# A change to a kernel

A Trainium2 kernel in Tile. Each change is traced through the code before it is run; then its result is given, and at the end why.

## The inputs

From the reference program:

~~~python
D_MODEL = 1024
BATCH = 1
SEQ = 512
DEPTH = 1
GRID_W = 64
CTX_LEN = 256
N_MIXERS = 2
N_A_LAYERS = (DEPTH + N_MIXERS - 1) // N_MIXERS
N_B_LAYERS = DEPTH // N_MIXERS
POOL_WINDOWS = (2, 4, 8, 16)
POOL_GROUPS = 4
POOL_GROUP_DIM = D_MODEL // POOL_GROUPS
NA_HEADS = 16
NA_HEAD_DIM = D_MODEL // NA_HEADS
WIN_H = 8
WIN_W = 16
COL_BAND = 2 * WIN_W
D_FF = 2816
CONV_W = 3
ADA_CHUNKS = 6
EPS = 1e-6
NEG_INF = -1e30
DEPTH_2 = 2
CHUNK = 64
Q_BLOCK = 128
N_HEADS = 16
HEAD_DIM = 64
D_ATT = N_HEADS * HEAD_DIM
SSM_GROUP = 16
D_SSM = D_MODEL
N_GROUPS = D_SSM // SSM_GROUP
STATE = 64
_FF_RAW = -(-8 * D_MODEL // 3)
D_FF_2 = -(-_FF_RAW // 256) * 256
N_FOX = (DEPTH_2 + 1) // 2
N_S5 = DEPTH_2 // 2
DT_MIN = 1e-3
DT_MAX = 1e-1
_drawn_inputs = setup_inputs
def setup_inputs(seed=0):
    out = dict(first_inputs(seed))
    for name, value in second_inputs(seed + 1).items():
        if name != "x":
            out[name + "_2"] = value
    return out
def setup_inputs(seed=0):
    import zlib
    import numpy as np
    out = dict(_drawn_inputs(seed))
    spreads = {}
    factors = {'ffn_conv_b': 3.846,
     'fox_q_gain_2': 4.061,
     'fox_k_gain_2': 4.102,
     's5_lam_re_2': 200.0,
     'mix_post_gain_2': 2.757,
     'ffn_post_gain_2': 3.717,
     's5_log_dt_2': 37.28,
     's5_lam_im_2': 34.456,
     's5_b_re_2': 48.048,
     's5_b_im_2': 48.224,
     's5_c_re_2': 48.864,
     's5_c_im_2': 48.12}
    for name, (base, spread) in spreads.items():
        noise = np.random.default_rng([zlib.crc32(name.encode()), seed]).standard_normal(out[name].shape)
        drawn = base * np.exp(spread * noise) if base else spread * noise
        out[name] = jnp.asarray(drawn.astype(out[name].dtype))
    for name, factor in factors.items():
        out[name] = (out[name] * factor).astype(out[name].dtype)
    return out
~~~

## The kernel

This version passes the check below. Parts that the changes do not touch are left out, as marked.

~~~python
from contextlib import ExitStack
import numpy as np
import concourse.bass as bass
import concourse.tile as tile
from concourse import mybir
from concourse._compat import with_exitstack
F32 = mybir.dt.float32
F32R = mybir.dt.float32r
I32 = mybir.dt.int32
AF = mybir.ActivationFunctionType
ALU = mybir.AluOpType
PSUM = bass.MemoryType.PSUM
S = 512
D = 1024
KD = 8
FF = 2816
EPS = 1e-6
PARTS = (5, 6, 5, 6)
NW = 8
RAW = 3
NSLOT = 51
HALF = 256
_COLS = {}
_n = 0
for _name, _w in (("c", 8), ("ada_b", 48), ("mix_pre", 8), ("mix_post", 8), ("ffn_pre", 8),
# ... lines 26 to 30 left out
NCOLS = _n
class Weights:
    def __init__(self, k, units):
        self.k, self.units = k, units
        self.nd = self.np = self.ng = self.freed = 0
        self.raw, self.ready = [], []
        self.limit = len(units)
    def dma(self):
        while self.nd < min(len(self.units), self.limit) and self.nd - self.np < RAW:
            ap = self.units[self.nd]
            t = self.k.wp.tile([128, 1024], F32, name="raw", tag="raw", bufs=RAW)
            t = t[:, :ap.shape[1]]
# ... lines 43 to 57 stand in the diff
    def fill(self):
        while self.np < min(len(self.units), self.limit, self.freed + NW):
            self.prep()
    def get(self):
        assert self.ready, "weights not ready"
        self.ng += 1
        return self.ready.pop(0)
    def retire(self, n):
        self.freed += n
        assert self.freed <= self.ng
        self.fill()
class Kern:
    def __init__(self, ctx, tc, a):
        self.tc, self.nc, self.a, self.ctx = tc, tc.nc, a, ctx
        nc = self.nc
        self.cp = ctx.enter_context(tc.tile_pool(name="cp", bufs=1))
        self.wp = ctx.enter_context(tc.tile_pool(name="wp", bufs=1))
        self.xp = ctx.enter_context(tc.tile_pool(name="xp", bufs=1))
        self.pp = ctx.enter_context(tc.tile_pool(name="pp", bufs=8, space=PSUM))
        self.sp = None
        self.dram = ctx.enter_context(tc.tile_pool(name="dr", bufs=1, space=bass.MemoryType.DRAM))
        self.bg = []
    def ps(self, name="ps"):
        return self.pp.tile([128, 512], F32, name=name, tag="ps", bufs=8)
    def s(self, name="s", dt=F32):
        return self.sp.tile([128, 512], dt, name=name, tag="s")
    def small(self, shape, name, dt=F32, bufs=2):
        return self.cp.tile(shape, dt, name=name, tag=name, bufs=bufs)
# ... lines 86 to 91 left out
    def cslice(self, name):
        o, w = _COLS[name]
        return self.cols[:, o:o + w]
    def mm3(self, out, lh, ll, rh, rl, start, stop):
        mm = self.nc.tensor.matmul
        mm(out, lh, rh, start=start, stop=False)
        mm(out, lh, rl, start=False, stop=False)
        mm(out, ll, rh, start=False, stop=stop)
    def split(self, src, hi, lo):
        self.nc.scalar.activation(hi, src, AF.Copy)
        self.nc.vector.tensor_tensor(lo, src, hi.bitcast(F32), op=ALU.subtract)
    def consts(self):
        nc = self.nc
        self.cols = self.cp.tile([128, NCOLS], F32, name="cols")
        nc.sync.dma_start(self.cols, self.a["cols"])
        self.ident = self.cp.tile([128, 128], F32, name="ident")
# ... lines 108 to 113 stand in the diff
            t = self.xp.tile([128, S], F32, name=f"x{k}")
            self.nc.sync.dma_start(t, self.a["x"][:, k, :])
            self.x.append(t)
    def sums(self, ps, ssq, tts):
        for t in tts:
            self.nc.tensor.matmul(ps[:, t:t + 1], ssq[:, t * 128:(t + 1) * 128], self.ones[:, 0:1],
                                  start=True, stop=True)
    def rsqrt(self, src, n, out, mean, eps):
        nc = self.nc
        nm = f"nr{n}"
        v = self.small([128, n], nm + "v")
        w = self.small([128, n], nm + "w")
        i = self.small([128, n], nm + "i", I32)
        ts, tt, stt = nc.vector.tensor_scalar, nc.vector.tensor_tensor, nc.vector.scalar_tensor_tensor
        th = [
            lambda: ts(v, src, mean, eps, op0=ALU.mult, op1=ALU.add),
            lambda: ts(w, src, 0.5 * mean, 0.5 * eps, op0=ALU.mult, op1=ALU.add),
            lambda: ts(i, v.bitcast(I32), 1, None, op0=ALU.logical_shift_right),
            lambda: ts(i, i, -1, 0x5F3759DF - 2 ** 31, op0=ALU.mult, op1=ALU.add),
        ]
        cur = i.bitcast(F32)
        for it in range(3):
            t = self.small([128, n], nm + f"t{it}")
            y = out if it == 2 else self.small([128, n], nm + f"y{it}")
            th += [
                lambda t=t, cur=cur: tt(t, cur, cur, op=ALU.mult),
                lambda t=t: tt(t, t, w, op=ALU.mult),
                lambda t=t, y=y, cur=cur: stt(y, t, 1.5, cur, op0=ALU.subtract, op1=ALU.mult),
            ]
            cur = y
        return th
    def bcast(self, ps, r, tts):
        for t in tts:
            self.nc.tensor.matmul(ps[:, t * 128:(t + 1) * 128], r[:, t:t + 1].to_broadcast([128, 128]),
                                  self.ident, start=True, stop=True)
    def boundary(self, fin, post, pre, nxt):
# ... lines 150 to 152 left out
        y = [self.s(f"y{m}") if fin.y is None else fin.y[m] for m in range(KD)]
        ssq = self.s("ssq")
        H = (slice(0, HALF), slice(HALF, S))
        def evac(m, h, ps):
            c = slice(0, S) if h is None else H[h]
            pc = slice(0, S) if h is None else slice(0, HALF)
            fin.evac(y[m], c, ps, pc)
# ... lines 160 to 162 left out
            q = self.s("sq")
            nc.scalar.activation(q[:, c], y[m][:, c], AF.Square)
            (nc.gpsimd if h is None else nc.vector).tensor_tensor(ssq[:, c], ssq[:, c], q[:, c], op=ALU.add)
        for m in range(KD - sk):
# ... lines 167 to 170 left out
            fin.retire(m)
# ... lines 172 to 177 left out
        sps = self.ps("sums")
        bps = self.ps("bc")
# ... lines 180 to 273 left out
        nxt.rs = rs
# ... lines 275 to 280 left out
class FFN:
# ... lines 282 to 285 left out
    def begin(self):
        k = self.k
        self.gu = [k.w.get() for _ in range(4)]
        self.gp = [k.ps("grp") for _ in range(4)]
# ... lines 290 to 292 left out
        for (wh, wl), p in zip(self.gu, self.gp):
# ... lines 294 to 297 left out
        for kk in range(KD):
            w = slice(kk * 128, (kk + 1) * 128)
            self.k.mm3(p, wu[0][:, w], wu[1][:, w], uh[kk], ul[kk], kk == 0, kk == KD - 1)
    def evac(self, m, pg, pv, quick):
        k, nc = self.k, self.k.nc
        h = k.s("h")
        if self.conv:
            acc = []
            for j, p in ((0, pg), (22, pv)):
                t = k.s("cv")
                nc.scalar.activation(t, p, AF.Identity, bias=k.col("conv_b", j + m),
                                     scale=k.col("conv_w", 44 + j + m))
# ... lines 310 to 334 left out
    def run(self):
# ... lines 336 to 338 left out
        for part, n in enumerate(PARTS):
# ... lines 340 to 346 left out
            for i, m in enumerate(ms):
# ... lines 348 to 353 left out
                for q in pend:
                    self.evac(*q, quick=(m == m0 - 1))
                    k.w.retire(2)
# ... lines 357 to 360 left out
            y = [k.s("yp") for _ in range(KD)] if part == 0 else self.y
            def yev(mm, p):
                if part == 0:
                    nc.scalar.activation(y[mm], p, AF.Copy)
                else:
                    nc.vector.tensor_tensor(y[mm], y[mm], p, op=ALU.add)
                k.w.retire(1)
            w0, w1 = k.w.get(), k.w.get()
            p0, p1 = k.ps("py"), k.ps("py")
            c = slice(0, S)
            t0 = [self.dthunk(w0, p0, j, c, n) for j in range(n)]
            t1 = [self.dthunk(w1, p1, j, c, n) for j in range(n)]
            for f in t0[:-1] + t1[:-1] + t0[-1:] + t1[-1:]:
                f()
            yev(0, p0)
            yev(1, p1)
            for mm in range(2, KD):
                w = k.w.get()
                p = k.ps("py")
                for j in range(n):
                    self.dthunk(w, p, j, c, n)()
                yev(mm, p)
# ... lines 383 to 385 left out
    def thunks(self, m, h, p):
        k = self.k
        if m not in self.fw:
            self.fw[m] = k.w.get()
        n = PARTS[-1]
        c = slice(0, S) if h is None else (slice(0, HALF), slice(HALF, S))[h]
        pc = slice(0, S) if h is None else slice(0, HALF)
        return [self.dthunk(self.fw[m], p[:, pc], j, c, n) for j in range(n)]
    def retire(self, m):
        if m < KD - self.skew:
            self.k.w.retire(1)
        elif m == KD - 1:
            self.k.w.retire(self.skew)
    def fin(self):
        return Fin(self)
class Fin:
    def __init__(self, f):
        self.f, self.skew, self.y = f, f.skew, f.y
    def psum(self, m):
        return self.f.k.ps()
    def thunks(self, m, h, p):
        return self.f.thunks(m, h, p)
    def retire(self, m):
        self.f.retire(m)
    def evac(self, y, c, ps, pc):
        self.f.k.nc.vector.tensor_tensor(y[:, c], y[:, c], ps[:, pc], op=ALU.add)
class Start:
    def __init__(self, k):
# ... lines 414 to 455 stand in the diff
        nc.vector.tensor_tensor(self.mods[:, c], self.dc[:, 0, c], self.dc[:, 1, c], op=ALU.add)
# ... lines 457 to 485 stand in the diff
        w = 2 << g
# ... lines 487 to 672 stand in the diff
            if i + 1 < KD:
                u1(i + 1)
            nc.vector.scalar_tensor_tensor(ul[i], xr[i], b, uh[i].bitcast(F32), op0=ALU.add, op1=ALU.subtract)
            nxt.group(i, None)
            if i == 3:
                k.w.limit = len(k.w.units)
                k.w.fill()
        k.bg += [lambda kk=kk: self.late(kk) for kk in range(9)]
        k.g2p = k.cp.tile([128, 8], F32, name="g2p")
    def late(self, n):
        k, nc = self.k, self.k.nc
        if n:
            self.dots(self.pc.pop(n - 1), 40 + n - 1)
        if n < 8:
            self.pc[n] = [k.s("ada5") for _ in range(2)]
            for i in range(2):
                nc.sync.dma_start(self.pc[n][i], k.a["ada_l"][n][:, i * 512:(i + 1) * 512])
        if n == 8:
            self.dcols(5, 8)
            nc.vector.tensor_tensor(k.g2p, self.mod(5), k.cslice("ffn_post"), op=ALU.mult)
class OutProj:
# ... lines 694 to 701 left out
    def mv(self, t, h):
        if not self.perm:
            return t if h is None else t[:, h * HALF:(h + 1) * HALF]
        if h is None:
            return t
        return t.rearrange("p (t j) -> p t j", t=8)[:, :, h * 32:(h + 1) * 32]
    def thunks(self, m, h, p, n=KD):
        if m not in self.w:
            self.w[m] = self.k.w.get()
        wh, wl = self.w[m]
        out = p if h is None else p[:, 0:HALF]
        def f(kk):
            ws = slice(kk * 128, (kk + 1) * 128)
            zh, zl = self.z[kk]
            self.k.mm3(out, wh[:, ws], wl[:, ws], self.mv(zh, h), self.mv(zl, h), kk == 0, kk == KD - 1)
        n0 = self.done.get(m, 0) if h is None else 0
        r = [lambda kk=kk: f(kk) for kk in range(n0, n)]
        if h is None:
            self.done[m] = n
        return r
    def retire(self, m):
        if m < KD - self.skew:
            self.k.w.retire(1)
        elif m == KD - 1:
            self.k.w.retire(self.skew)
    def evac(self, y, c, ps, pc):
        if self.perm:
            nj = (pc.stop - pc.start) // 8
# ... lines 730 to 734 left out
class Fox:
# ... lines 736 to 738 left out
    def begin(self):
        k = self.k
        self.gu = [k.w.get() for _ in range(4)]
        self.gp = [k.ps("grp") for _ in range(4)]
    def group(self, kk, h):
        uh, ul = self.u
        mm = self.k.nc.tensor.matmul
        for t in ((0, 1), (2, 3))[h] if h is not None else range(4):
            tc = slice(t * 128, (t + 1) * 128)
            for c in range(2):
                wh, wl = self.gu[2 * c + kk // 4]
# ... lines 750 to 756 left out
        for wh, wl in us:
# ... lines 758 to 764 left out
        for kk in range(KD):
# ... lines 766 to 774 left out
                p = k.ps("pc")
# ... lines 776 to 813 left out
    def qk_tr(self, pr):
# ... lines 815 to 817 left out
        for j in range(2):
# ... lines 819 to 822 left out
            hi, lo = k.s("qkh", F32R), k.s("qkl", F32R)
# ... lines 824 to 849 left out
        nc.scalar.activation(e, e, AF.Exp, scale=-1.0)
        nc.scalar.activation(l, e, AF.Ln, bias=k.ones[0:16, 0:1])
        nc.vector.tensor_tensor(z, z, l, op=ALU.subtract)
        on = k.s("fo")[0:16, :]
        nc.gpsimd.memset(on, 1.0)
        c = k.s("fc")[0:16, :]
        nc.vector.tensor_tensor_scan(c, on, z, 0.0, op0=ALU.mult, op1=ALU.add)
        nc.scalar.activation(e, c, AF.Copy, scale=-1.0)
# ... lines 858 to 864 left out
    SEG = ((0, 0, 128), (0, 128, 384), (1, 0, 384), (2, 0, 512))
# ... lines 866 to 879 left out
        self.bias[h] = b3
    def sc(self, h):
# ... lines 882 to 898 left out
        bias = self.bias.pop(h)
        for b in range(4):
# ... lines 901 to 903 left out
            nc.vector.tensor_tensor_reduce(out=s3[i][:, c0:c1], in0=p3[i][:, o:o + n], in1=bias[i][:, c0:c1],
                                           op0=ALU.add, op1=ALU.max, scale=1.0, scalar=-3.0e38,
                                           accum_out=mx[:, b:b + 1])
            nc.vector.tensor_scalar(nm[:, b:b + 1], mx[:, b:b + 1], -1.0, None, op0=ALU.mult)
            nc.scalar.activation(s3[i][:, c0:c1], s3[i][:, c0:c1], AF.Exp, bias=nm[:, b:b + 1],
                                 accum_out=rsum[:, b:b + 1])
# ... lines 910 to 915 left out
    def tr(self, h):
        k, nc = self.k, self.k.nc
        s3 = self.p.pop(h)
        ps = [k.ps("ptr") for _ in range(3)]
        pt = [k.s("pT") for _ in range(3)]
        for j in range(4):
            i, o = ((0, 0), (1, 0), (2, 0), (1, 384))[j]
            for b in range(j, 4):
                si, c0, _ = self.SEG[b]
# ... lines 925 to 968 left out
    def og_tr(self, g):
        k, nc = self.k, self.k.nc
        og = self.og.pop(g)
        for f in range(2):
# ... lines 973 to 976 left out
            hi, lo = k.s("ogh", F32R), k.s("ogl", F32R)
# ... lines 978 to 981 left out
        self.qr, self.qkT, self.v, self.ck, self.bias = {}, {}, {}, {}, {}
# ... lines 983 to 1010 left out
        for kind, i in (("q", 3), ("v", 1), ("q", 4), ("q", 5), ("g", 0), ("v", 2), ("q", 6), ("v", 3),
                        ("q", 7), ("g", 1), ("g", 2), ("g", 3)):
# ... lines 1013 to 1053 left out
class S5Prep:
# ... lines 1055 to 1063 left out
        self.st, self.bc = {}, {}
# ... lines 1065 to 1079 left out
    def init0(self):
# ... lines 1081 to 1104 left out
        nb = self.cst[:, 64:73, None].to_broadcast([128, 9, 32])
# ... lines 1106 to 1118 left out
        nc.scalar.activation(sn, sn, AF.Sin, scale=-1.0, bias=self.hpi)
# ... lines 1120 to 1126 left out
    def init2(self):
        k, nc = self.k, self.k.nc
        tt = nc.vector.tensor_tensor
# ... lines 1130 to 1134 left out
        tt(t[1], lre, lre, op=ALU.mult)
        tt(t[2], lim, lim, op=ALU.mult)
        tt(t[1], t[1], t[2], op=ALU.add)
        nc.vector.reciprocal(t[1], t[1])
        tt(t[2], nre, lre, op=ALU.mult)
        tt(t[3], aim, lim, op=ALU.mult)
        tt(t[2], t[2], t[3], op=ALU.add)
        tt(self.zr, t[2], t[1], op=ALU.mult)
        tt(t[2], aim, lre, op=ALU.mult)
        tt(t[3], nre, lim, op=ALU.mult)
        tt(t[2], t[2], t[3], op=ALU.subtract)
        tt(self.zi, t[2], t[1], op=ALU.mult)
    def elem(self, i):
# ... lines 1148 to 1154 left out
        ar, ai = wc[:, 0:256], wc[:, 256:512]
        bc = self.bc.pop(i)
# ... lines 1157 to 1168 left out
        cb = lambda x: f(x)[:, :, None, :].to_broadcast([128, 2, 9, 16])
        pw = lambda x: x.rearrange("p (n r) -> p r n", n=9)[:, p0:p0 + 2, :, None].to_broadcast([128, 2, 9, 16])
        v(q(cr), cb(cre), pw(self.pr), op=ALU.mult)
        v(q(t3), cb(cim), pw(self.pi), op=ALU.mult)
        v(cr, cr, t3, op=ALU.subtract)
        v(q(ci), cb(cre), pw(self.pi), op=ALU.mult)
        v(q(t3), cb(cim), pw(self.pr), op=ALU.mult)
# ... lines 1176 to 1180 left out
        g(q(ar), bb(br), n8(0), op=ALU.mult)
        g(q(t4), bb(bi), n8(1), op=ALU.mult)
        g(ar, ar, t4, op=ALU.subtract)
# ... lines 1184 to 1194 left out
    def mats(self, i):
# ... lines 1196 to 1201 left out
        for h in range(2):
            hr = slice(64 * h, 64 * h + 64)
            for ri, c in ((0, cr), (1, ci)):
                src = c[hr].rearrange("p (r x) -> p r x", r=2)[:, :, 16:144]
# ... lines 1206 to 1230 left out
class S5:
    def __init__(self, k, prep):
        self.k, self.prep = k, prep
    def begin(self):
        k = self.k
        self.gu = [k.w.get() for _ in range(4)]
        self.gp = [k.ps("grp") for _ in range(4)]
# ... lines 1238 to 1271 left out
    def sv(self, m):
# ... lines 1273 to 1286 left out
        tt, gt = nc.vector.tensor_tensor, nc.gpsimd.tensor_tensor
        ar, ai, br, bi = a[:, 0:256], a[:, 256:512], b[:, 0:256], b[:, 256:512]
        tt(ar, vr, c, op=ALU.mult)
        tt(br, vi, s, op=ALU.mult)
        tt(ai, vi, c, op=ALU.mult)
        tt(bi, vr, s, op=ALU.mult)
        tt(ar, ar, br, op=ALU.add)
        tt(ai, ai, bi, op=ALU.subtract)
        nc.vector.tensor_tensor_scan(br, d0, ar, 0.0, op0=ALU.mult, op1=ALU.add)
# ... lines 1296 to 1302 left out
        gt(ar, br, c, op=ALU.mult)
        gt(ai, br, s, op=ALU.mult)
        tt(w1, bi, s, op=ALU.mult)
        tt(w2, bi, c, op=ALU.mult)
# ... lines 1307 to 1333 left out
    def gelu(self, m):
# ... lines 1335 to 1337 left out
        hi, lo = k.s("yh", F32R), k.s("yl", F32R)
        k.split(yt, hi, lo)
        self.yhl[m] = (hi, lo)
    def glu(self, m, ks, p, w):
        wh, wl = w
        for kk in ks:
# ... lines 1344 to 1346 left out
    def glu_ev(self, m, p):
# ... lines 1348 to 1351 left out
        nc.scalar.activation(t, p, AF.Tanh, scale=0.5)
        nc.vector.scalar_tensor_tensor(t, t, 1.0, y, op0=ALU.add, op1=ALU.mult)
        hi, lo = k.s("zh", F32R), k.s("zl", F32R)
        nc.scalar.activation(hi, t, AF.Copy, scale=0.5)
        nc.vector.scalar_tensor_tensor(lo, t, 0.5, hi.bitcast(F32), op0=ALU.mult, op1=ALU.subtract)
        self.z.append((hi, lo))
        k.w.retire(1)
    def run(self):
# ... lines 1360 to 1373 left out
        gw, gp = [], []
# ... lines 1375 to 1382 left out
        for t in range(11):
# ... lines 1384 to 1400 left out
            if t < 4:
                self.ua(4 + t, pu.pop(4 + t))
                k.w.retire(1)
            if t >= 3:
                self.gelu(t - 3)
        for m in range(NG):
            self.glu(m, (7,), gp[m], gw[m])
            self.glu_ev(m, gp[m])
        for m in range(NG, 8):
            w, p = k.w.get(), k.ps("pg5")
# ... lines 1411 to 1419 left out
def _step(self):
    if self.bg:
        self.bg.pop(0)()
Kern.step = _step
def ffn_units(up, down):
    u = []
    m = 0
    for p, n in enumerate(PARTS):
        for _ in range(n):
            u += [up[m, 0], up[m, 1]]
            m += 1
        for yy in range(KD):
            u.append(down[p][yy])
    return u
def prestart(k, nxt, pre):
    nc = k.nc
    nxt.begin()
    uh = [k.s("uh", F32R) for _ in range(KD)]
    ul = [k.s("ul", F32R) for _ in range(KD)]
    nxt.u = (uh, ul)
    ssq = k.s("ssq2")
    for i in range(KD):
        g = k.col(*pre(i))
        nc.scalar.activation(uh[i], k.x[i], AF.Copy, scale=g)
        nc.vector.scalar_tensor_tensor(ul[i], k.x[i], g, uh[i].bitcast(F32), op0=ALU.mult, op1=ALU.subtract)
        if i == 0:
            nc.scalar.activation(ssq, k.x[i], AF.Square)
        else:
            q = k.s("sq")
            nc.scalar.activation(q, k.x[i], AF.Square)
            nc.gpsimd.tensor_tensor(ssq, ssq, q, op=ALU.add)
        nxt.group(i, None)
    sp2 = k.ps("sums2")
    k.sums(sp2, ssq, (0, 1, 2, 3))
    nxt.rs = k.small([128, 4], "rs")
    for g in k.rsqrt(sp2[:, 0:4], 4, nxt.rs, 1.0 / D, EPS):
        g()
@with_exitstack
def body(ctx, tc, a, phases):
    k = Kern(ctx, tc, a)
# ... lines 1460 to 1466 stand in the diff
                                                           a["fox_v0"][:, 1632:]]
            for kind, i in (("q", 2), ("q", 3), ("v", 1), ("q", 4), ("q", 5), ("g", 0), ("v", 2), ("q", 6),
                            ("v", 3), ("q", 7), ("g", 1), ("g", 2), ("g", 3)):
                t = {"q": a["fox_qk"], "v": a["fox_v"], "g": a["fox_g"]}[kind]
                i = i - 1 if kind == "v" else i
                units += [t[i][:, 0:1024], t[i][:, 1024:2048]]
            units += [a["fox_out"][m] for m in range(8)]
        if ph == "m1":
            for nm in ("s5_win", "s5_glu", "s5_wout"):
                units += [a[nm][m] for m in range(8)]
        if ph in ("w0", "w1"):
            i = int(ph[1])
            units += ffn_units(a["sw_up"][i], [a["sw_d%d" % p][i] for p in range(len(PARTS))])
# ... lines 1480 to 1487 stand in the diff
                for f in k.prep.first + k.prep.todo:
                    f()
            elif "p1" not in phases:
                k.bg += k.prep.first
        objs = [make(k, ph) for ph in phases]
        if phases[0] == "p1":
            Start(k).run(objs[0])
            if "m1" in phases:
                k.bg += k.prep.first
        else:
            k.w.fill()
            prestart(k, objs[0], objs[0].pre)
        for o, nx, ph in zip(objs, objs[1:] + [None], phases):
            if ph == "w0" and "m1" in phases:
                k.bg += k.prep.todo
# ... lines 1503 to 1506 left out
def list_units(t, n, parts):
    r = []
    for i in range(n):
        w = t[i].shape[1] // parts
        r += [t[i][:, j * w:(j + 1) * w] for j in range(parts)]
    return r
def make(k, ph):
    i = int(ph[1])
    if ph == "p1":
        o = FFN(k, True)
        o.post = lambda j: ("g2p", j)
    if ph[0] == "m":
        o = Fox(k) if i == 0 else S5(k, k.prep)
# ... lines 1520 to 1524 left out
def cols_array(ins):
    v = np.zeros((128, NCOLS), np.float32)
    def put(name, arr, off=0):
        o, w = _COLS[name]
        arr = np.asarray(arr).reshape(-1, 128).T
        v[:, o + off:o + off + arr.shape[1]] = arr
    put("c", ins["c"])
    put("ada_b", ins["ada_b"])
    for n, s in (("mix_pre", "mix_pre_g"), ("mix_post", "mix_post_g"), ("ffn_pre", "ffn_pre_g"),
# ... lines 1534 to 1537 left out
    put("qg", np.concatenate([np.asarray(ins["fox_q_gain_2"]).ravel()] * 2))
    put("kg", np.concatenate([np.asarray(ins["fox_k_gain_2"]).ravel()] * 2))
    return v
def up_units(g, u):
    r = [np.asarray(w).reshape(8, 128, 22, 128).transpose(2, 1, 0, 3).reshape(22, 128, 1024) for w in (g, u)]
    return np.ascontiguousarray(np.stack(r, 1))
def down_units(w):
    out = []
    h0 = 0
    for n in PARTS:
        b = np.asarray(w)[h0 * 128:(h0 + n) * 128].reshape(n, 128, 8, 128).transpose(2, 1, 0, 3)
        out.append(np.ascontiguousarray(b.reshape(8, 128, n * 128)))
        h0 += n
    return out
def ssm_order():
    return np.arange(128).reshape(8, 16).T.ravel()
def tok_units(w):
    w = np.asarray(w)
    return w.reshape(8, 128, w.shape[1]).transpose(1, 0, 2).reshape(128, -1)
def sq_units(w):
    return np.ascontiguousarray(np.asarray(w).reshape(8, 128, 8, 128).transpose(2, 1, 0, 3).reshape(8, 128, 1024))
def host_arrays(ins):
    f = {}
    w = np.asarray(ins["ada_w"])[0].reshape(1024, 6, 1024)[:, :5]
# ... lines 1562 to 1567 stand in the diff
                                     .transpose(0, 3, 1, 2, 4).reshape(2, 128, 1024))
    t = np.arange(S)
    e = np.zeros((4, 16), np.float32)
# ... lines 1571 to 1578 stand in the diff
        f["f1_d%d" % p] = d
    w = np.asarray(ins["fox_w_in_2"])[0]
    f["fox_qk"] = np.stack([tok_units(np.concatenate([w[:, i * 128:(i + 1) * 128],
                                                      w[:, 1024 + i * 128:1024 + (i + 1) * 128]], 1)) for i in range(8)])
    f["fox_v0"] = tok_units(np.concatenate([w[:, 2048:2304], w[:, 4096:4112]], 1))
    f["fox_v"] = np.stack([tok_units(w[:, 2048 + i * 256:2048 + (i + 1) * 256]) for i in range(1, 4)])
    f["fox_g"] = np.stack([tok_units(w[:, 3072 + i * 256:3072 + (i + 1) * 256]) for i in range(4)])
    f["fox_out"] = sq_units(np.asarray(ins["fox_w_out_2"])[0])
    i8 = lambda n: np.asarray(ins[n])[0]
    cpt = lambda v: v.reshape(32, 2, 64).transpose(1, 2, 0).reshape(128, 32)
    f["s5_par"] = np.ascontiguousarray(np.concatenate(
        [cpt(i8("s5_lam_re_2")), cpt(i8("s5_lam_im_2")),
         cpt(np.broadcast_to(i8("s5_log_dt_2")[:, None], (64, 64)))], 1))
    b4 = [i8(n).reshape(32, 2, 64, 16).transpose(1, 2, 0, 3).reshape(128, 32, 16) for n in ("s5_b_re_2", "s5_b_im_2")]
    c4 = [i8(n).transpose(0, 2, 1).reshape(32, 2, 64, 16).transpose(1, 2, 0, 3).reshape(128, 32, 16)
          for n in ("s5_c_re_2", "s5_c_im_2")]
    f["s5_bc"] = np.ascontiguousarray(np.stack(b4 + c4, 1).reshape(128, 4, 16, 32).transpose(2, 0, 1, 3).reshape(16, 128, 128))
    f["s5_d"] = np.ascontiguousarray(i8("s5_d_2").reshape(64, 16).T)
    row = np.concatenate([np.arange(1, 65), np.arange(9), [0.0], np.ones(63)]).astype(np.float32)
    f["s5_cst"] = np.ascontiguousarray(np.broadcast_to(row, (128, 137)))
    for n, w in (("s5_win", "s5_w_in_2"), ("s5_glu", "s5_w_glu_2"), ("s5_wout", "s5_w_out_2")):
        o = (np.arange(8)[:, None] * 128 + ssm_order()[None]).ravel()
# ... lines 1601 to 1606 left out
    f["bf"] = np.ascontiguousarray(np.asarray(ins["fox_b_f_2"]).reshape(16, 1))
    f["x"] = np.ascontiguousarray(np.asarray(ins["x"])[0].T.reshape(8, 128, 512).transpose(1, 0, 2))
    f["cols"] = cols_array(ins)
    f["ident"] = np.eye(128, dtype=np.float32)
# ... lines 1611 to 1615 left out
def kernel(**inputs):
# ... lines 1617 to 1621 left out
    for name, v in host.items():
        arrays[f"in_{name}_dram"] = v
        aps[name] = nc.dram_tensor(f"in_{name}_dram", v.shape, mybir.dt.from_np(v.dtype), kind="ExternalInput").ap()
    aps["out"] = nc.dram_tensor("out_0_dram", (128, 8, 512), F32, kind="ExternalOutput").ap()
    with tile.TileContext(nc) as tc:
        body(tc, aps, ("p1", "m0", "w0", "m1", "w1"))
    r = run_bass_kernel_spmd(nc, [arrays], core_ids=[0])
    y = r.results[0]["out_0_dram"]
    return np.ascontiguousarray(y.transpose(1, 0, 2).reshape(1024, 512).T)[None]
~~~

## The check

Each version is built for the chip and then run in the instruction-level simulator with its race detector on. The run must end, and the outputs must be finite and agree with the reference within bounds. A version can fail by a data race, a semaphore race, a deadlock, NaN or inf, wrong values, a read of memory that it has not written, or a refusal by the build. The simulator fills memory that was never written with NaN and refuses most reads of bytes that still belong to an earlier tile. Tile gives a tile its slot at its first write; tiles of one tag take their slots in the order in which the code first writes them, while other ready work may be reordered; a deadlock over slots is found when the kernel is built.

## Change 1, to the kernel above

~~~diff
--- before.py
+++ after.py
@@ -43,15 +43,16 @@
             self.k.nc.sync.dma_start(t, ap)
             self.raw.append(t)
             self.nd += 1
-    def prep(self):
+    def prep(self, eng=None):
         nc = self.k.nc
+        eng = eng or nc.vector
         self.dma()
         t = self.raw.pop(0)
         n = t.shape[1]
         hi = self.k.wp.tile([128, 1024], F32R, name="whi", tag="whi", bufs=NW)[:, :n]
         lo = self.k.wp.tile([128, 1024], F32R, name="wlo", tag="wlo", bufs=NW)[:, :n]
         nc.scalar.activation(hi, t, AF.Copy)
-        nc.vector.tensor_tensor(lo, t, hi.bitcast(F32), op=ALU.subtract)
+        eng.tensor_tensor(lo, t, hi.bitcast(F32), op=ALU.subtract)
         self.ready.append((hi, lo))
         self.np += 1
         self.dma()
@@ -108,6 +109,8 @@
         nc.sync.dma_start(self.ident, self.a["ident"])
         self.ones = self.cp.tile([128, 2], F32, name="ones")
         nc.gpsimd.memset(self.ones, 1.0)
+        self.row1 = self.cp.tile([1, 128], F32, name="row1")
+        nc.gpsimd.memset(self.row1, 1.0)
     def load_x(self):
         self.x = []
         for k in range(KD):
@@ -414,42 +417,70 @@
         self.k = k
     def issue(self, n):
         k = self.k
-        for j, i, pe in self.queue[:n]:
-            if pe:
-                t = k.wp.tile([128, 1024], F32, name="adap", tag="raw", bufs=RAW)
-            else:
-                t = k.wp.tile([128, 1024], F32, name="adad", tag="whi" if j == 2 else "wlo", bufs=NW)
-            k.nc.sync.dma_start(t, k.a["ada_p" if pe else "ada_d"][j, i])
-            self.pc[j, i, pe] = t
+        for j, i, kind in self.queue[:n]:
+            if j == "w":
+                k.w.limit = i
+                k.w.dma()
+                continue
+            if j == "pool":
+                t = k.wp.tile([128, 1024], F32, name="poolw", tag="raw", bufs=RAW)
+                k.nc.sync.dma_start(t, k.a["pool"][i])
+                self.pw[i] = t
+                continue
+            src = k.a["ada_q"][j, i - 4] if i >= 4 else k.a["ada_" + kind][j, i]
+            tag, nb = ("wlo", NW) if kind == "d" or i >= 4 else ("whi", NW)
+            if (j, i) in ((1, 0), (1, 1), (1, 2), (0, 1), (0, 2), (0, 3)) and kind == "p":
+                tag, nb = "raw", RAW
+            t = k.wp.tile([128, 1024], F32, name="ada" + kind, tag=tag, bufs=nb)
+            k.nc.sync.dma_start(t, src)
+            self.pc[j, i, kind] = [t[:, 0:512], t[:, 512:1024]]
         self.queue = self.queue[n:]
     def dots(self, t, col):
         for i in range(2):
             self.k.nc.vector.tensor_tensor_reduce(out=t[i], in0=t[i], in1=self.csb[i], op0=ALU.mult, op1=ALU.add,
                                                   scale=1.0, scalar=0.0, accum_out=self.dc[:, i, col:col + 1])
     def dve(self, j, i):
-        t = self.pc.pop((j, i, False))
-        self.dots([t[:, 0:512], t[:, 512:1024]], j * 8 + 4 + i)
+        self.dots(self.pc.pop((j, i, "d")), j * 8 + 4 + i)
+    def pool(self, j, i):
+        t = self.pc[j, i, "d"]
+        for h in range(2):
+            self.k.nc.gpsimd.tensor_tensor(t[h], t[h], self.csb[h], op=ALU.mult)
+    def pool_sum(self, j, i):
+        t = self.pc.pop((j, i, "d"))
+        c = j * 8 + 4 + i
+        for h in range(2):
+            self.k.nc.scalar.activation(t[h], t[h], AF.Copy, accum_out=self.dc[:, h, c:c + 1])
     def pe(self, j, i):
         k, nc = self.k, self.k.nc
-        if i == 0:
-            self.row[j] = k.ps("ar")
-        t = self.pc.pop((j, i, True))
-        for h in range(2):
-            kk = 2 * i + h
-            nc.tensor.matmul(self.row[j][0:1, :], self.cs[:, kk:kk + 1], t[:, h * 512:(h + 1) * 512],
+        if i in (0, 4):
+            self.row[j, i // 4] = k.ps("ar")
+        t = self.pc.pop((j, i, "p"))
+        p = self.row[j, i // 4]
+        w = 512 if i < 4 else 256
+        n = 1024 // w
+        for h in range(n):
+            kk = n * (i % 4) + h
+            nc.tensor.matmul(p[0:1, 0:w], self.cs[:, kk:kk + 1], t[h * w // 512][:, h * w % 512:h * w % 512 + w],
                              start=kk == 0, stop=kk == 7)
-        if i == 3:
-            r = k.s("arow")
-            nc.scalar.activation(r[0:1, :], self.row.pop(j)[0:1, :], AF.Copy)
-            self.arow[j] = r
-    def pcols(self, j):
+    def prow(self, j, q=0):
+        k = self.k
+        self.arow[j, q] = k.s("arow")
+        w = 256 if q else 512
+        k.nc.scalar.activation(self.arow[j, q][0:1, 0:w], self.row.pop((j, q))[0:1, 0:w], AF.Copy)
+    def pcols(self, j, q=0):
         k, nc = self.k, self.k.nc
         p = k.ps("ac")
-        r = self.arow.pop(j)
-        for i in range(4):
+        r = self.arow.pop((j, q))
+        n = 2 if q else 4
+        for i in range(n):
             nc.tensor.matmul(p[:, i:i + 1], r[0:1, i * 128:(i + 1) * 128], k.ones[0:1, 0:1], start=True, stop=True)
-        c = slice(j * 8, j * 8 + 4)
-        nc.vector.tensor_tensor(self.mods[:, c], p[:, 0:4], k.cslice("ada_b")[:, c], op=ALU.add)
+        c = slice(j * 8 + 4 * q, j * 8 + 4 * q + n)
+        nc.vector.tensor_tensor(self.mods[:, c], p[:, 0:n], k.cslice("ada_b")[:, c], op=ALU.add)
+    def warm(self, n):
+        k = self.k
+        p = k.ps("warm")
+        for _ in range(n):
+            k.nc.tensor.matmul(p[:, 0:128], k.ident, k.ident, start=True, stop=True)
     def dcols(self, j, n):
         nc = self.k.nc
         c = slice(j * 8 + 8 - n, j * 8 + 8)
@@ -457,29 +488,40 @@
         nc.vector.tensor_tensor(self.mods[:, c], self.mods[:, c], self.k.cslice("ada_b")[:, c], op=ALU.add)
     def mod(self, j):
         return self.mods[:, j * 8:(j + 1) * 8]
-    def norm(self, parts):
-        k, nc = self.k, self.k.nc
-        sp = k.ps("sums")
+    def sums(self, q):
+        k, nc = self.k, self.k.nc
+        if self.sp is None:
+            self.sp, self.ns = k.ps("sums"), 0
         for t in range(4):
-            for i, q in enumerate(parts):
-                nc.tensor.matmul(sp[:, t:t + 1], q[:, t * 128:(t + 1) * 128], k.ones[:, 0:1],
-                                 start=i == 0, stop=i == len(parts) - 1)
+            nc.tensor.matmul(self.sp[:, t:t + 1], q[:, t * 128:(t + 1) * 128], k.ones[:, 0:1],
+                             start=self.ns == 0, stop=False, skip_group_check=True)
+            self.ns += 1
+    def root(self):
+        k = self.k
         r = k.small([128, 4], "rs")
-        for g in k.rsqrt(sp[:, 0:4], 4, r, 1.0 / D, EPS):
+        for g in k.rsqrt(self.sp[:, 0:4], 4, r, 1.0 / D, EPS):
             g()
-        p = k.ps("bc")
-        k.bcast(p, r, range(4))
+        self.sp = None
+        return r
+    def bcast(self, r):
+        p = self.k.ps("bc")
+        self.k.bcast(p, r, range(4))
         return p
-    def square(self, i, src):
+    def square(self, i, src, plan):
         k, nc = self.k, self.k.nc
         q = k.s("sq")
         nc.scalar.activation(q, src, AF.Square)
-        if i in (0, 1, 7):
+        n = plan[i]
+        if n == len(self.sq):
             self.sq.append(q)
-        elif i % 2 == 0:
-            nc.gpsimd.tensor_tensor(self.sq[0], self.sq[0], q, op=ALU.add)
         else:
-            nc.vector.tensor_tensor(self.sq[1], self.sq[1], q, op=ALU.add)
+            (nc.vector if n else nc.gpsimd).tensor_tensor(self.sq[n], self.sq[n], q, op=ALU.add)
+        if n not in plan[i + 1:]:
+            self.late_sums.append(self.sq[n])
+    def flush(self):
+        for q in self.late_sums:
+            self.sums(q)
+        self.late_sums = []
     def window(self, i, eng):
         k, nc = self.k, self.k.nc
         g = i // 2
@@ -487,186 +529,251 @@
         tt = eng.tensor_tensor
         u = self.xr[i]
         out = k.s("win")
+        if eng is nc.gpsimd:
+            uw = k.s("uw")
+            nc.scalar.activation(uw, u, AF.Copy, scale=float(w))
         e = w // 2
         ec = self.edge[:, 16 * g:16 * g + 16]
         if w == 2:
             tt(out[:, 1:512], u[:, 0:511], u[:, 1:512], op=ALU.add)
             tt(out[:, 0:1], u[:, 0:1], ec[:, 0:1], op=ALU.mult)
         else:
-            a = k.wp.tile([128, 1024], F32, name="win", tag="whi", bufs=NW)[:, 0:528]
-            b = k.wp.tile([128, 1024], F32, name="win2", tag="whi", bufs=NW)[:, 0:528] if w > 4 else None
+            bufs = list(self.scr[eng])
+            a = bufs.pop(0)
             lo, hi = 1, 527
-            nc.gpsimd.memset(a[:, 0:8], 0.0)
-            nc.gpsimd.memset(a[:, 521:528], 0.0)
-            nc.gpsimd.tensor_copy(a[:, 8:9], u[:, 0:1])
-            nc.gpsimd.tensor_copy(a[:, 520:521], u[:, 511:512])
+            eng.tensor_copy(a[:, 8:9], u[:, 0:1])
+            eng.tensor_copy(a[:, 520:521], u[:, 511:512])
             tt(a[:, 9:520], u[:, 0:511], u[:, 1:512], op=ALU.add)
             d = 1
             while 4 * d < w:
                 lo, hi = lo + d, hi - d
+                b = bufs.pop(0)
                 tt(b[:, lo:hi], a[:, lo - d:hi - d], a[:, lo + d:hi + d], op=ALU.add)
-                a, b = b, a
+                a = b
                 d *= 2
             tt(out, a[:, 8 - d:520 - d], a[:, 8 + d:520 + d], op=ALU.add)
             tt(out[:, 0:e], out[:, 0:e], ec[:, 0:e], op=ALU.mult)
             tt(out[:, 512 - e:512], out[:, 512 - e:512], ec[:, 16 - e:16], op=ALU.mult)
+        if eng is nc.gpsimd:
+            tt(out, out, uw, op=ALU.subtract)
+        else:
+            eng.scalar_tensor_tensor(out, u, -float(w), out, op0=ALU.mult, op1=ALU.add)
         self.win[i] = out
+    def pool_split(self, i):
+        t = self.pw[i]
+        self.pw[i] = [[self.k.s("pw", F32R) for _ in range(2)] for _ in range(2)]
+        for h in range(2):
+            hi, src = self.pw[i][0][h], t[:, h * 512:(h + 1) * 512]
+            self.k.nc.scalar.activation(hi, src, AF.Copy)
+            self.k.nc.gpsimd.tensor_tensor(self.pw[i][1][h], src, hi.bitcast(F32), op=ALU.subtract)
     def run(self, nxt):
+        self.pw = {}
+        self.late_sums = []
         k, nc = self.k, self.k.nc
         self.pc, self.row, self.arow, self.win = {}, {}, {}, {}
         self.mods = k.cp.tile([128, 48], F32, name="mods")
         self.dc = k.cp.tile([128, 2, 48], F32, name="dc")
         self.cs = k.cp.tile([128, 8], F32, name="cs")
-        self.edge = k.cp.tile([128, 72], F32, name="edge")
+        self.edge = k.cp.tile([128, 64], F32, name="edge")
         self.csb = [k.s("csb") for _ in range(2)]
-        for i in range(2):
-            nc.sync.dma_start(self.csb[i], k.a["c_row"][0:1, i * 512:(i + 1) * 512].to_broadcast([128, 512]))
         nc.sync.dma_start(self.edge, k.a["edge"])
-        order = (1, 0, 2, 4, 3)
-        self.queue = [(j, i, pe) for j in order for i in range(4) for pe in (True, False)]
+        pd = lambda j: [(j, i, kind) for i in range(4) for kind in "pd"]
+        pq = lambda j: [(j, 0, "p"), (j, 2, "d"), (j, 1, "p"), (j, 3, "d"), (j, 2, "p"), (j, 4, "p"), (j, 3, "p"), (j, 5, "p")]
+        self.queue = pq(1) + pq(0) + [("pool", 0, ""), ("pool", 1, "")] + pd(2)
+        self.queue += pd(4) + [("w", i + 1, "") for i in range(3)] + pd(3)
         x = k.x
         self.issue(6)
+        self.sp = None
+        self.scr = {}
+        for eng in (nc.vector, nc.gpsimd):
+            self.scr[eng] = [k.wp.tile([128, 1024], F32, name="win", tag="whi", bufs=NW)[:, 0:528] for _ in range(3)]
+            nc.gpsimd.memset(self.scr[eng][0][:, 0:8], 0.0)
+            nc.gpsimd.memset(self.scr[eng][0][:, 521:528], 0.0)
+        mw = k.small([128, 8], "mw", bufs=1)
+        for g in range(4):
+            nc.gpsimd.memset(mw[:, 2 * g:2 * g + 2], 1.0 / (2 << g))
+        nc.gpsimd.tensor_tensor(mw, mw, k.cslice("mix_pre"), op=ALU.mult)
+        self.issue(4)
         nc.scalar.activation(self.cs, k.cslice("c"), AF.Silu)
+        cb = []
+        for h in range(2):
+            cb.append(k.ps("cb"))
+            nc.tensor.matmul(cb[h], k.row1, k.crow[h][0:1, :], start=True, stop=True)
+        self.warm(14)
         self.sq = []
         for i in range(KD):
-            self.square(i, x[i])
+            self.square(i, x[i], (0, 1, 0, 1, 0, 1, 2, 3))
             if i == 5:
-                for h in range(2):
-                    nc.scalar.activation(self.csb[h], self.csb[h], AF.Silu)
+                self.flush()
+        self.flush()
+        for h in range(2):
+            nc.scalar.activation(self.csb[h], cb[h], AF.Silu)
         def pe(j, i):
             self.pe(j, i)
             self.issue(2)
+        r = self.root()
         pe(1, 0)
-        bc = self.norm(self.sq)
+        bc = self.bcast(r)
         bcs = k.s("bcs")
         nc.scalar.activation(bcs, bc, AF.Copy)
         pe(1, 1)
         xr = self.xr = [k.s("xr") for i in range(KD)]
-        for i in (6, 4):
+        for i in (6, 4, 7):
             nc.gpsimd.tensor_tensor(xr[i], x[i], bcs, op=ALU.mult)
             self.window(i, nc.gpsimd)
-        for i in (0, 1):
+        pe(1, 2)
+        for i in (0, 1, 2, 3, 5):
             nc.vector.tensor_tensor(xr[i], x[i], bc, op=ALU.mult)
-            self.dve(1, i)
+        self.dve(1, 2)
         for i in (0, 1):
             self.window(i, nc.vector)
-        pe(1, 2)
+        self.dve(1, 3)
+        self.pe(1, 4)
         pe(1, 3)
-        for i in (2, 3, 5, 7):
-            nc.vector.tensor_tensor(xr[i], x[i], bc, op=ALU.mult)
-        self.dve(1, 2)
-        self.dve(1, 3)
+        self.pe(1, 5)
+        self.prow(1)
+        self.prow(1, 1)
         pe(0, 0)
         self.pcols(1)
-        self.dcols(1, 4)
+        self.pcols(1, 1)
+        self.dcols(1, 2)
         for i in (2, 3):
             self.window(i, nc.vector)
-        self.pe(0, 1)
-        k.w.limit = 1
-        k.w.dma()
-        self.dve(0, 0)
+        pe(0, 1)
         self.window(5, nc.vector)
-        self.pe(0, 2)
-        k.w.limit = 2
-        k.w.dma()
-        self.dve(0, 1)
-        self.window(7, nc.vector)
         self.dve(0, 2)
+        pe(0, 2)
+        self.pe(0, 4)
+        self.dve(0, 3)
         pe(0, 3)
+        self.pe(0, 5)
         gm = k.small([128, 8], "gm", bufs=1)
-        ngm = k.small([128, 8], "ngm", bufs=1)
         nsh = k.small([128, 8], "nsh", bufs=1)
-        nc.vector.scalar_tensor_tensor(gm, self.mod(1), 1.0, k.cslice("mix_pre"), op0=ALU.add, op1=ALU.mult)
-        nc.vector.tensor_scalar(ngm, gm, -1.0, None, op0=ALU.mult)
-        nc.vector.tensor_tensor(gm, gm, self.edge[:, 64:72], op=ALU.mult)
-        self.dve(0, 3)
+        nc.vector.scalar_tensor_tensor(gm, self.mod(1), 1.0, mw, op0=ALU.add, op1=ALU.mult)
+        self.prow(0)
+        self.prow(0, 1)
         self.pcols(0)
-        self.dcols(0, 4)
+        self.pcols(0, 1)
+        self.dcols(0, 2)
         sh = self.mod(0)
         nc.vector.tensor_scalar(nsh, sh, -1.0, None, op0=ALU.mult)
-        k.w.fill()
-        wu = [k.w.get(), k.w.get()]
-        self.issue(4)
+        self.issue(2)
         pe(2, 0)
         pe(2, 1)
+        self.warm(2)
+        self.pool_split(0)
+        self.pool_split(1)
         y = [None] * KD
         z = [None] * KD
         self.sq = []
         def pool_mm(g):
-            wh, wl = wu[g // 2]
+            wh, wl = self.pw[g // 2]
+            r = []
             for mt in range(2):
                 p = k.ps("pp")
                 for kt in range(2):
-                    o = (g % 2) * 512 + kt * 256 + mt * 128
+                    o = slice(kt * 256 + mt * 128, kt * 256 + mt * 128 + 128)
                     zh, zl = z[2 * g + kt]
-                    k.mm3(p, wh[:, o:o + 128], wl[:, o:o + 128], zh, zl, kt == 0, kt == 1)
-                i = 2 * g + mt
+                    k.mm3(p, wh[g % 2][:, o], wl[g % 2][:, o], zh, zl, kt == 0, kt == 1)
+                r.append((2 * g + mt, p))
+            return r
+        def yev(r):
+            for i, p in r:
                 y[i] = k.s("y")
-                if mt:
+                if i % 2:
                     nc.vector.tensor_scalar(y[i], p, k.col("pool_scale", i), None, op0=ALU.mult)
                 else:
                     nc.scalar.activation(y[i], p, AF.Copy, scale=k.col("pool_scale", i))
-                self.square(i, y[i])
+                self.square(i, y[i], (0, 0, 0, 0, 0, 0, 0, 1))
         def z1(i):
-            nc.scalar.activation(self.win[i], self.win[i], AF.Identity, scale=gm[:, i:i + 1], bias=sh[:, i:i + 1])
-            nc.vector.scalar_tensor_tensor(xr[i], xr[i], ngm[:, i:i + 1], self.win[i], op0=ALU.mult, op1=ALU.add)
+            w = self.win[i]
+            nc.vector.tensor_scalar(w, w, gm[:, i:i + 1], sh[:, i:i + 1], op0=ALU.mult, op1=ALU.add)
         def z2(i):
             b = nsh[:, i:i + 1]
+            w = self.win[i]
             h, l = k.s("zh", F32R), k.s("zl", F32R)
-            nc.scalar.activation(h, xr[i], AF.Identity, bias=b)
-            nc.vector.scalar_tensor_tensor(l, xr[i], b, h.bitcast(F32), op0=ALU.add, op1=ALU.subtract)
+            nc.scalar.activation(h, w, AF.Identity, bias=b)
+            nc.vector.scalar_tensor_tensor(l, w, b, h.bitcast(F32), op0=ALU.add, op1=ALU.subtract)
             z[i] = h, l
+        r = []
         for i in range(KD + 1):
             if i < KD:
                 z1(i)
             if i:
                 z2(i - 1)
             if i and i % 2 == 0:
-                pool_mm(i // 2 - 1)
-            if i in (2, 4):
-                pe(2, 2 + (i - 2) // 2)
-            if i == 6:
-                self.dve(2, 0)
-                self.dve(2, 1)
-        k.w.retire(2)
+                q = r
+                r = pool_mm(i // 2 - 1)
+                if i == 4:
+                    pe(2, 2)
+                yev(q)
+                if i in (6, 8):
+                    self.dve(2, i // 2 - 3)
+        pe(2, 3)
+        yev(r)
+        self.prow(2)
+        self.flush()
         self.dve(2, 2)
         self.dve(2, 3)
+        for i in range(1, 4):
+            self.pool(4, i)
+            self.pool_sum(4, i)
+        r = self.root()
         self.pcols(2)
+        self.dve(4, 0)
+        gp = k.small([128, 8], "gp", bufs=1)
         self.dcols(2, 4)
-        gp = k.small([128, 8], "gp", bufs=1)
         nc.vector.tensor_tensor(gp, self.mod(2), k.cslice("mix_post"), op=ALU.mult)
-        bc = self.norm(self.sq)
-        for i in range(4):
-            pe(4, i)
-        self.pcols(4)
-        for i in range(4):
-            self.dve(4, i)
-        self.dcols(4, 4)
-        gm2 = k.small([128, 8], "gm2", bufs=1)
-        nc.vector.scalar_tensor_tensor(gm2, self.mod(4), 1.0, k.cslice("ffn_pre"), op0=ALU.add, op1=ALU.mult)
+        bc = self.bcast(r)
+        pe(4, 0)
+        pe(4, 1)
+        self.issue(len(self.queue))
+        self.pool(3, 0)
         self.sq = []
         for i in range(KD):
             t = k.s("xt")
             nc.vector.scalar_tensor_tensor(t, y[i], gp[:, i:i + 1], bc, op0=ALU.mult, op1=ALU.mult)
-            (nc.gpsimd if i % 2 else nc.vector).tensor_tensor(x[i], x[i], t, op=ALU.add)
-            self.square(i, x[i])
-        for i in range(4):
-            pe(3, i)
-        k.w.limit = 6
-        k.w.fill()
-        for i in range(4):
-            self.dve(3, i)
-        bc = self.norm(self.sq)
+            nc.vector.tensor_tensor(x[i], x[i], t, op=ALU.add)
+            if i in (1, 2):
+                self.pe(4, 1 + i)
+            elif i == 3:
+                self.pe(3, 0)
+            if i == 6:
+                self.prow(4)
+            if i == 7:
+                self.pe(3, 1)
+            self.square(i, x[i], (0, 0, 0, 0, 0, 0, 0, 1))
+        self.pe(3, 2)
+        self.flush()
+        k.w.prep(nc.gpsimd)
+        k.w.prep(nc.gpsimd)
+        self.pool_sum(3, 0)
+        self.dve(3, 1)
+        self.dve(3, 2)
+        r = self.root()
+        self.pcols(4)
+        self.warm(4)
+        bc = self.bcast(r)
+        self.pe(3, 3)
+        self.prow(3)
+        self.dcols(4, 4)
+        gm2 = k.small([128, 8], "gm2", bufs=1)
+        nc.vector.scalar_tensor_tensor(gm2, self.mod(4), 1.0, k.cslice("ffn_pre"), op0=ALU.add, op1=ALU.mult)
+        self.dve(3, 3)
+        def u1(i):
+            nc.vector.scalar_tensor_tensor(xr[i], x[i], gm2[:, i:i + 1], bc, op0=ALU.mult, op1=ALU.mult)
+        u1(0)
         self.pcols(3)
         self.dcols(3, 4)
         sh2 = self.mod(3)
-        nxt.begin()
+        k.w.limit = 4
+        k.w.prep()
+        k.w.prep(nc.gpsimd)
         uh = [k.s("uh", F32R) for _ in range(KD)]
         ul = [k.s("ul", F32R) for _ in range(KD)]
+        nxt.begin()
         nxt.u = (uh, ul)
-        def u1(i):
-            nc.vector.scalar_tensor_tensor(xr[i], x[i], gm2[:, i:i + 1], bc, op0=ALU.mult, op1=ALU.mult)
-        u1(0)
+        self.warm(4)
         for i in range(KD):
             b = sh2[:, i:i + 1]
             nc.scalar.activation(uh[i], xr[i], AF.Identity, bias=b)
@@ -1460,7 +1567,6 @@
     units = []
     for ph in phases:
         if ph == "p1":
-            units += [a["pool"][i] for i in range(2)]
             units += ffn_units(a["f1_up"], [a["f1_d%d" % p] for p in range(len(PARTS))])
         if ph == "m0":
             units += list_units(a["fox_qk"], 8, 2)[:4] + [a["fox_v0"][:, :816], a["fox_v0"][:, 816:1632],
@@ -1480,8 +1586,12 @@
     k.w = Weights(k, units)
     with tc.manual_schedule():
         k.consts()
+        k.sp = ctx.enter_context(tc.tile_pool(name="sp", bufs=NSLOT))
+        if "p1" in phases:
+            k.crow = [k.s("crow") for _ in range(2)]
+            for i in range(2):
+                k.nc.sync.dma_start(k.crow[i][0:1, :], a["c_row"][0:1, i * 512:(i + 1) * 512])
         k.load_x()
-        k.sp = ctx.enter_context(tc.tile_pool(name="sp", bufs=NSLOT))
         if "m1" in phases:
             k.prep = S5Prep(k)
             if "w0" not in phases:
@@ -1562,6 +1672,8 @@
     f["ada_p"] = np.ascontiguousarray(w[:, :, :512].reshape(4, 2, 128, 5, 512).transpose(3, 0, 2, 1, 4)
                                       .reshape(5, 4, 128, 1024))
     f["ada_d"] = np.ascontiguousarray(w[:, :, 512:].transpose(1, 2, 0).reshape(5, 4, 128, 1024))
+    f["ada_q"] = np.ascontiguousarray(w[:, :2, 512:768].reshape(2, 4, 128, 2, 256).transpose(3, 0, 2, 1, 4)
+                                      .reshape(2, 2, 128, 1024))
     f["ada_l"] = np.ascontiguousarray(np.asarray(ins["ada_w"])[0][:, 5120:].T.reshape(8, 128, 1024))
     f["c_row"] = np.ascontiguousarray(np.asarray(ins["c"]).reshape(1, 1024))
     f["pool"] = np.ascontiguousarray(np.asarray(ins["pool_w"])[0].reshape(2, 2, 2, 128, 256)
@@ -1571,8 +1683,7 @@
     for g, w in enumerate((2, 4, 8, 16)):
         r = w / (np.minimum(t + w // 2, S) - np.maximum(t - w // 2, 0)).astype(np.float32)
         e[g, :8], e[g, 8:] = r[:8], r[-8:]
-    e = np.concatenate([e.ravel(), np.repeat(1.0 / np.array([2, 4, 8, 16], np.float32), 2)]).reshape(1, 72)
-    f["edge"] = np.ascontiguousarray(np.broadcast_to(e, (128, 72)))
+    f["edge"] = np.ascontiguousarray(np.broadcast_to(e.reshape(1, 64), (128, 64)))
     w = np.asarray(ins["ffn_w_up"])[0]
     f["f1_up"] = up_units(w[:, :FF], w[:, FF:])
     for p, d in enumerate(down_units(np.asarray(ins["ffn_w_down"])[0])):
~~~

### Trace

1. Hunks in order.
   - `prep(eng)`: the engine of the `wlo` subtract.
   - `consts`: new `row1` [1,128].
   - `issue`: a mixed queue over tags `raw` (3 slots), `whi` (8) and `wlo` (8).
   - `pool`/`pool_sum`: dot products on GpSimd and ScalarE.
   - `pe`/`prow`/`pcols`: rows of 512 or 256 columns, keyed `(j, q)`.
   - `warm`: matmuls whose result is never read.
   - `sums`/`root`/`bcast`/`flush`: one shared PSUM tile.
   - `square`: a plan tuple.
   - `window`: persistent scratch, with `w*u` subtracted.
   - `pool_split`: weights in eight `s` tiles.
   - `run`: reordered.
   - Units lose `pool`; `crow` and the `sp` pool move earlier.
   - Host: `ada_q` is added and `edge` becomes 64 wide.

2. Host layout against `pe`. `ada_q` reshapes 1024 rows to (2,4,128) and columns 512:768 of chunks 0 and 1, then transposes to (j, piece, partition, 4, 256). For i=4, `n=4` and kk = 0..3; for i=5, kk = 4..7. Operand slices for h=0..3 are t[0][0:256], t[0][256:512], t[1][0:256] and t[1][256:512]. That matches. For i<4, w=512 and kk = 2i+h, as before. `start=kk == 0` falls on i=0 or i=4, each in its own bank, so interleaving `pe(1,4)` with `pe(1,3)` clears no bits of the other group.

3. Column coverage of `mods`. For j=1 and 0, `pcols(j)` fills 0..3, `pcols(j,1)` fills 4..5, and `dcols(j,2)` fills 6..7 from `dve(j,2)` and `dve(j,3)`. For j=2: four `dve` calls, two in the loop at i=6 and 8 and two after it, then `dcols(2,4)`. For j=4: `dve(4,0)` plus `pool`/`pool_sum` 1..3. For j=3: `pool` 0 plus `dve` 1..3. Each `dcols` follows all its parts. Every `prow` follows its last `pe`: for j=4, pieces 2 and 3 run at i=1 and 2, and `prow(4)` at i=6.

4. Shared sums bank: does `start` only on the first matmul lose columns 1..3? The Trainium skill (PSUM) says `first_mm` clears the bits of the whole bank in the written quadrants, and a later matmul without it overwrites where the bit is clear and adds where it is set. With ns=0 column 0 is written and the bits of 1..3 are clear, so ns=1..3 overwrite. The next `q` has ns=4..7 and accumulates. `self.sp = None` in `root` restarts this. Plan (0,1,0,1,0,1,2,3): `sq[0]` enters `late_sums` at i=4, `sq[1]` at i=5, the others at 6 and 7. Plan (0 seven times, 1): entries at 6 and 7. Each sum is used once. Missing `stop` has no hardware effect, and `skip_group_check=True` covers the group check.

5. Window scratch. Only `scr[eng][0]` is zeroed, at 0:8 and 521:528. Does a later window soil it? Its writes are 8:9, 520:521 and 9:520; the loop writes `bufs[1]` and `bufs[2]`, and `a = b` no longer swaps back. For w=16: b[2:526] reads a[1:525] and a[3:527]; c[4:524] reads b[2:522] and b[6:526]; the output reads c[4:516] and c[12:524]. For w=8: reads b[6:518] and b[10:522]. For w=4: a[7:519] and a[9:521]. All are written. The vector engine's third scratch is never touched, so it takes no slot at a first write.

6. Values. `out` becomes sum − w·u, and `gm` is (1+scale)·mix_pre/w through `mw`, whose columns 2g and 2g+1 hold 1/(2<<g). The product equals the old win·gm − xr·gm_full. `z1` adds `sh` and `z2` removes it, as before. Edge factors are applied before the subtraction, so they touch only the sum. No reader of `edge[:, 64:72]` remains.

7. `csb` now comes from `matmul(cb[h], k.row1, k.crow[h][0:1, :])`: K=1, M=128, N=512, one bank. `crow` is loaded under `"p1" in phases`, `row1` is memset in `consts`, and Silu fills `csb` before any `dve` or `pool`. GpSimd operands in `pool`, `pool_split`, `mw` and `prep(nc.gpsimd)` are all SBUF; xr 6, 4 and 7 use `bcs`, not the PSUM `bc`.

8. Tag `wlo`. After 6+4 issues: 12d, 13d, 14p, 15p, 02d = 5. After `pe(1,0)`, `pe(1,1)` and `pe(1,2)`: 03d, 04p, 05p = 8, exactly full. `dve(1,2)`, `dve(1,3)`, `pe(1,4)` and `pe(1,5)` free four before 20d. Later 20d..23d and 40d..43d reach 8 at i=4, and the next `wlo` write, 30d, comes after the `dve(2,*)` calls. Tag `whi`: at most four used GpSimd/vector scratches with 13p and 00p, then v1 joining 20p and 21p; under 8. Later 42p, 43p and 30p..33p make 6, and most are read before the first `prep`.

9. Tag `raw`. First 10p, 11p, 12p; 01p, 02p and 03p follow as `pe(1,0..2)` release them. `pe(1,3)` then issues queue entries 16 and 17, `poolw` 0 and 1, with 01p, 02p and 03p all live. The release of 01p and 02p is `pe(0,1)` and `pe(0,2)`, written later. Is that a cycle? The sync queue stalls at `poolw` 0. The data of 00p, 01p, 02p, 03p, 04p, 05p, 02d and 03d were all issued ahead of it. The tensor path to `pe(0,1)` needs `prow(1)` on ScalarE, `pcols(1)`, PSUM slots and vector work, whose inputs come from already issued loads. Nothing there needs a later sync DMA, so the engines have no cycle. A builder that placed everything in one total order would be stuck here; how `manual_schedule` places a blocked DMA is not printed, so this stays a risk.

10. Later `raw` use. `pool_split` reads both pool tiles before the `("w", 1..3)` entries load units 0..2. Two `prep` calls, then `limit = 4` and two more, give exactly four ready pairs for `nxt.begin()`. The removed `get` pair and `retire(2)` go with the removed pool units, so `freed <= ng` holds.

11. PSUM slots: early tiles are cb×2, sums, ar, bc and warm, under 8. In the pool loop: ar(2), two old and two new `pp`, five. At `begin`: bc, four `grp`, warm. `s` slots at the pool loop: csb 2, xr 8, pw 8, win 8 falling, z about 6, y rising to 8; below 51. The `cp` growth is about half a KiB.

12. Weighing. Indices, bits, producers and slots all close. The riskiest new access is the `poolw` load into a full `raw` tag. It closes by `pe(0,1)` and `pe(0,2)` reading tiles already issued, leaving only a build-time deadlock as the alternative. A pass is forecast.

Verdict before the run: it passes the check (chance of passing: 77 in 100).

### Result

The version passed the check.

## Why change 1 passed

A near version was refused by the build:

~~~text
ValueError: I-262: Engine Pool is invalid for TensorScalarPtr instruction. Must be DVE. A scalar_tensor_tensor runs only on the Vector engine (DVE), and the compiler refuses the program. Use nc.vector.scalar_tensor_tensor
  line 1726, in kernel: body(tc, aps, ("p1", "m0", "w0", "m1", "w1"))
  line 1592, in body: Start(k).run(objs[0])
  line 613, in run: self.window(i, nc.gpsimd)
  line 554, in window: eng.scalar_tensor_tensor(out, out, 1.0 / w, u, op0=ALU.mult, op1=ALU.subtract)
~~~

From that version to this one:

~~~diff
--- before.py
+++ after.py
@@ -530,4 +530,7 @@
         u = self.xr[i]
         out = k.s("win")
+        if eng is nc.gpsimd:
+            uw = k.s("uw")
+            nc.scalar.activation(uw, u, AF.Copy, scale=float(w))
         e = w // 2
         ec = self.edge[:, 16 * g:16 * g + 16]
@@ -552,5 +555,8 @@
             tt(out[:, 0:e], out[:, 0:e], ec[:, 0:e], op=ALU.mult)
             tt(out[:, 512 - e:512], out[:, 512 - e:512], ec[:, 16 - e:16], op=ALU.mult)
-        eng.scalar_tensor_tensor(out, out, 1.0 / w, u, op0=ALU.mult, op1=ALU.subtract)
+        if eng is nc.gpsimd:
+            tt(out, out, uw, op=ALU.subtract)
+        else:
+            eng.scalar_tensor_tensor(out, u, -float(w), out, op0=ALU.mult, op1=ALU.add)
         self.win[i] = out
     def pool_split(self, i):
@@ -584,4 +590,8 @@
             nc.gpsimd.memset(self.scr[eng][0][:, 0:8], 0.0)
             nc.gpsimd.memset(self.scr[eng][0][:, 521:528], 0.0)
+        mw = k.small([128, 8], "mw", bufs=1)
+        for g in range(4):
+            nc.gpsimd.memset(mw[:, 2 * g:2 * g + 2], 1.0 / (2 << g))
+        nc.gpsimd.tensor_tensor(mw, mw, k.cslice("mix_pre"), op=ALU.mult)
         self.issue(4)
         nc.scalar.activation(self.cs, k.cslice("c"), AF.Silu)
@@ -640,5 +650,5 @@
         gm = k.small([128, 8], "gm", bufs=1)
         nsh = k.small([128, 8], "nsh", bufs=1)
-        nc.vector.scalar_tensor_tensor(gm, self.mod(1), 1.0, k.cslice("mix_pre"), op0=ALU.add, op1=ALU.mult)
+        nc.vector.scalar_tensor_tensor(gm, self.mod(1), 1.0, mw, op0=ALU.add, op1=ALU.mult)
         self.prow(0)
         self.prow(0, 1)
@@ -729,4 +739,6 @@
             elif i == 3:
                 self.pe(3, 0)
+            if i == 6:
+                self.prow(4)
             if i == 7:
                 self.pe(3, 1)
@@ -737,11 +749,11 @@
         k.w.prep(nc.gpsimd)
         self.pool_sum(3, 0)
-        self.prow(4)
         self.dve(3, 1)
         self.dve(3, 2)
         r = self.root()
         self.pcols(4)
+        self.warm(4)
+        bc = self.bcast(r)
         self.pe(3, 3)
-        bc = self.bcast(r)
         self.prow(3)
         self.dcols(4, 4)
~~~

The change could most easily have broken on GpSimd operand and opcode legality, because `self.window(i, nc.gpsimd)` runs the window code for channels 6, 4 and 7. The near version ended `window` with `eng.scalar_tensor_tensor(out, out, 1.0 / w, u, ...)` for either engine. The build refused it: "Engine Pool is invalid for TensorScalarPtr instruction. Must be DVE." That rule comes from the message.

This version guards it with `if eng is nc.gpsimd:`. ScalarE makes `uw` as `w*u`, GpSimd runs only `tt(out, out, uw, op=ALU.subtract)`, and `eng.scalar_tensor_tensor(out, u, -float(w), ...)` is left to the vector branch. The other window operations are `tensor_copy` and `tensor_tensor`.

Both branches now leave `sum - w*u`, where the near version left `sum/w - u`. The missing 1/w sits in `mw`, set to `1.0 / (2 << g)` for columns 2g and 2g+1, multiplied by `mix_pre` and read by `gm`. The widths 2, 4, 8 and 16 are powers of two, so the moved factor costs no accuracy barring overflow or underflow. The operands `out`, `u`, `uw` and `mw` are all in SBUF, where GpSimd may work.

On a chip. No chip run of this version is shown, and a pass in the simulator leaves that open.

The trace in hindsight. The forecast was right. Steps 2 to 6 and 8 to 10 carried it: layout, bank bits, scratch ranges, scaling and slot counts all recount correctly. There is a gap: step 7 checks the memory of GpSimd operands for `pool`, `pool_split`, `mw` and `prep(nc.gpsimd)`. No step asks which opcode `window` sends to GpSimd, which is where the near version was refused, and step 12 ranks the `poolw` load as riskiest instead. Step 9 left open how `manual_schedule` places a DMA blocked on a full `raw` tag; the pass settles that the build accepts this order. Step 11 rests partly on estimated tile counts.

To carry over. When a helper takes the engine as a parameter, check every opcode it issues against each engine passed in, not only operand memory: here `scalar_tensor_tensor` is accepted on the vector engine alone. When the repair moves a scale factor elsewhere, check that both branches leave the same scaling and that the consumer applies it once.
